# A change to a kernel

A Trainium2 kernel in Tile. Each change is traced through the code before it is run; then its result is given, and at the end why.

## The reference

~~~python
import numpy as np
def setup_inputs():
    batch, n_heads, seq_t, seq_s, channels = 8, 12, 512, 512, 64
    return {
        "x": np.random.randn(batch, n_heads, seq_t, channels).astype(np.float32),
        "y": np.random.randn(batch, n_heads, seq_s, channels).astype(np.float32),
    }
def reference(x: np.ndarray, y: np.ndarray) -> np.ndarray:
    return np.einsum('bhtc,bhsc->bhts', x, y).astype(np.float32)
import numpy as _np_drawn
_drawn = setup_inputs
def setup_inputs():
    _np_drawn.random.seed(105514959)
    return _drawn()
~~~

## The kernel

This version passes the check below.

~~~python
from contextlib import ExitStack
import concourse.bass as bass
import concourse.tile as tile
from concourse import bass_utils, mybir
from concourse._compat import with_exitstack
@with_exitstack
def kernel_body(
    ctx: ExitStack,
    tc: tile.TileContext,
    x: bass.AP,
    y: bass.AP,
    out: bass.AP,
):
    nc = tc.nc
    B, H, T, C = x.shape
    _, _, S, _ = y.shape
    P = 128
    G = 16
    Q = P // G
    R = T // Q
    NG = B * H // G
    NH = 2 * NG
    V = G // 4
    K = 8
    E = R // K
    D = 32
    SLOTS = 5
    TURNS = NH // 2
    fp32 = mybir.dt.float32
    bf16 = mybir.dt.bfloat16
    u32 = mybir.dt.uint32
    COPY = mybir.ActivationFunctionType.Copy
    assert C == 2 * D and S == T and R == 2 * D and Q * V == D
    xv = x.rearrange("b h t c -> (b h t c)").rearrange("(g p n) -> g p n", p=P, n=R * C)
    yv = y.rearrange("b h t c -> (b h t c)").rearrange("(g p n) -> g p n", p=P, n=R * C)
    ov = out.rearrange("b h t s -> (b h t s)").rearrange(
        "(o u h q n) -> o h q u n", u=2, h=V, q=Q * E, n=K * S
    )
    sb = ctx.enter_context(tc.tile_pool(name="sb", bufs=1))
    ps = ctx.enter_context(tc.tile_pool(name="ps", bufs=1, space=bass.MemoryType.PSUM))
    slots = [sb.tile([P, K * S], fp32, name=f"slot{i}") for i in range(SLOTS)]
    xks = [sb.tile([P, R, C], bf16, name=f"xk{i}") for i in range(NG - 1)]
    ybs = [[sb.tile([P, R // 2 * D], u32, name=f"yb{h}{i}") for i in range(NG - 1 + h)] for h in range(2)]
    xbs = [sb.tile([P, K * E * D], u32, name=f"xb{half}") for half in range(2)]
    xTs = [sb.tile([P, K * D * E], u32, name=f"xT{i}") for i in range(2)]
    yTs = [sb.tile([P, D * R // 2], u32, name=f"yT{i}") for i in range(2)]
    pms = [ps.tile([P, 4, S], fp32, name=f"pm{i}") for i in range(2)]
    engines = {"act": nc.scalar, "dve": nc.vector, "pool": nc.gpsimd, "pe": nc.tensor, "sp": nc.sync}
    sems, ticks, known, snaps, writer, readers = {}, {}, {e: {} for e in engines}, {}, {}, {}
    def need(name, points, known_by=None):
        best = {}
        for p, v in points:
            if known[name].get(p, 0) < v:
                best[p] = max(best.get(p, 0), v)
        for p, v in list(best.items()):
            if any(snaps[q, w].get(p, 0) >= v for q, w in best.items() if q != p):
                del best[p]
        if known_by is not None:
            assert all(p in dict(known_by) and v <= dict(known_by)[p] for p, v in best.items())
        for p, v in best.items():
            if known_by is None:
                engines[name].wait_ge(sems[p], v)
            known[name][p] = v
            for q, w in snaps[p, v].items():
                known[name][q] = max(known[name].get(q, 0), w)
    lanes = {"act": ("act", "ev"), "dve": ("dve", "tr")}
    def emit(name, make, reads=(), writes=(), dma=None, lane=None, known_by=None):
        points = [writer[r] for r in (*reads, *writes) if r in writer]
        points += [v for w in writes for v in readers.get(w, ())]
        if name == "pool" and name in ticks:
            points.append((name, ticks[name]))
        need(name, points, known_by)
        p, step = (lane or name, 1) if dma is None else (f"dma{dma}", 16)
        if p not in sems:
            sems[p] = tc.alloc_semaphore(p)
        if make is not None:
            make().then_inc(sems[p], step)
        at = (p, ticks.get(p, 0) + step)
        ticks[p] = at[1]
        snaps[at] = {**known[name], p: at[1]}
        if dma is None:
            for q in lanes.get(name, (name,)):
                snaps[at][q] = ticks.get(q, 0)
        for r in reads:
            readers.setdefault(r, []).append(at)
        for w in writes:
            writer[w], readers[w] = at, []
    made_slots, loaded = [], {}
    in_front = ["dve", "pool", "dve", "act"]
    def copy(name, dst, src, reads, writes):
        emit(
            name,
            lambda: nc.scalar.activation(dst, src, COPY)
            if name == "act"
            else engines[name].tensor_copy(dst, src),
            reads,
            writes,
        )
    def both(i):
        return [("slot", i, 0), ("slot", i, 1)]
    def slot():
        made_slots.append(len(made_slots) % SLOTS)
        return made_slots[-1]
    def load(n):
        i = loaded[n] = slot()
        emit(
            "sp",
            lambda: nc.sync.dma_start(slots[i], (yv if n % 2 else xv)[n // 2]),
            writes=both(i),
            dma=i,
        )
    def compress(n):
        i = loaded.pop(n)
        g = n // 2
        if n % 2 == 0:
            xk = g % (NG - 1)
            dst = xks[xk].rearrange("p r c -> p (r c)")
            copy("act", dst, slots[i], both(i), [("xk", xk)])
            return
        ys = slots[i].rearrange("p (r c) -> p r c", c=C)
        for half in range(2):
            b = g % (NG - 1 + half)
            yv2 = ybs[half][b].bitcast(bf16).rearrange("p (j c w) -> p j w c", j=R // 2, w=2)
            for ch in range(2):
                copy(
                    in_front[2 * half + ch],
                    yv2[ch * 64:(ch + 1) * 64],
                    ys[half * 64:(half + 1) * 64, :, ch * D:(ch + 1) * D].rearrange(
                        "p (j w) c -> p j w c", w=2
                    ),
                    both(i),
                    [("yb", half, b, ch)],
                )
    def mix(i, name, part):
        g, half = divmod(i, 2)
        ch, u = divmod(part, 2)
        lo = half * 64 + u * D
        xk = g % (NG - 1)
        xv2 = xbs[half].bitcast(bf16).rearrange("p (k e c u) -> p k e c u", k=K, e=E, u=2)
        copy(
            name,
            xv2[part * D:(part + 1) * D, :, :, :, u],
            xks[xk][lo:lo + D, :, ch * D:(ch + 1) * D].rearrange("p (e k) c -> p k e c", k=K),
            [("xk", xk)],
            [("xb", half, part)],
        )
    def transposes(i):
        g, half = divmod(i, 2)
        b = g % (NG - 1 + half)
        emit(
            "dve",
            lambda: nc.vector.transpose(
                xTs[half].rearrange("p (k r e) -> p k e r", k=K, e=E),
                xbs[half].rearrange("p (k e c) -> p k e c", k=K, e=E),
            ),
            [("xb", half, part) for part in range(4)],
            [("xT", half)],
        )
        emit(
            "dve",
            lambda: nc.vector.transpose(
                yTs[half].rearrange("p (r j) -> p j r", r=D),
                ybs[half][b].rearrange("p (j c) -> p j c", c=D),
            ),
            [("yb", half, b, ch) for ch in range(2)],
            [("yT", half)],
            lane="tr",
        )
    def products(o, k):
        evicted = 2 * o + k // 4 + 1
        emit("pe", None, [("xT", o // V % 2), ("yT", o // V % 2)], [("pm", k // 4)],
             known_by=[("ev", evicted), ("tr", o // V + 1)])
    def all_products():
        with nc.tensor.Fori(0, TURNS, 1) as t:
            for j in range(2 * V):
                half, h = divmod(j, V)
                xT = xTs[half].bitcast(bf16).rearrange("p (k h m) -> p k h m", k=K, h=V)
                yT = yTs[half].bitcast(bf16)
                if h == 0:
                    nc.tensor.wait_ge(sems["tr"], t * 2 + half + 1)
                for pm in range(2):
                    nc.tensor.wait_ge(sems["ev"], t * (4 * V) + 2 * j + pm + 1)
                    for b in range(4):
                        last = nc.tensor.matmul(
                            pms[pm][:, b, :], xT[:, 4 * pm + b, h, :], yT[:, h * S:(h + 1) * S],
                            start=True, stop=True,
                        )
                    last.then_inc(sems["pe"], 1)
    def store(o, s):
        i, h = divmod(o, V)
        emit(
            "sp",
            lambda: nc.sync.dma_start(ov[i, h], slots[s]),
            reads=both(s),
            dma=s,
        )
    def result(o, s):
        for k in range(0, K, 4):
            pm = k // 4
            products(o, k)
            emit(
                "act",
                lambda: nc.scalar.activation(
                    slots[s][:, k * S:(k + 4) * S], pms[pm].rearrange("p j s -> p (j s)"), COPY
                ),
                [("pm", pm)],
                [("slot", s, pm)],
                lane="ev",
            )
        store(o, s)
    def prepare(i):
        if i < NH:
            transposes(i)
        if i + 1 < NH:
            for part in range(4):
                mix(i + 1, "dve", part)
    with tc.tile_critical():
        sems["ev"] = tc.alloc_semaphore("ev")
        ticks["ev"] = 2
        nc.scalar.sem_inc(sems["ev"], 2)
        for g in range(SLOTS):
            load(g)
        for half, name in enumerate(("dve", "pool")):
            emit(
                name,
                lambda: engines[name].memset(xbs[half], 0.0),
                writes=[("xb", half, part) for part in range(4)],
            )
        front = []
        for n in range(2 * NG):
            if n == 11:
                result(3, slot())
            compress(n)
            mix(n // 4, "pool", n % 4)
            if n == 4:
                transposes(0)
            if n < 5:
                load(n + SLOTS)
            elif n in (6, 8):
                load(n // 2 + 7)
            elif n < 10:
                front.append(slot())
            if n > 7 and n < 11:
                result(n - 8, front[n - 8])
            if n == 9:
                transposes(1)
        prepare(2)
        for o in range(V, V * NH):
            result(o, slot())
            if o % V == V - 1:
                prepare(o // V + 2)
        all_products()
        for i, name in enumerate(("dve", "pool", "dve", "pool", "act")):
            need(name, [(f"dma{i}", ticks[f"dma{i}"])])
_INS = ['x', 'y']
_OUTS = [((8, 12, 512, 512), 'float32')]
def kernel(**inputs):
    import numpy as _np
    import concourse.bacc as _bacc
    import concourse.tile as _tile
    from concourse import mybir as _mybir
    from concourse.bass_utils import run_bass_kernel_spmd as _run
    nc = _bacc.Bacc("TRN2", target_bir_lowering=False, num_devices=1)
    arrays, args = {}, []
    for name in _INS:
        a = _np.ascontiguousarray(inputs[name])
        if a.dtype.kind in "iu":
            a = a.astype(_np.int64)
        arrays[f"in_{name}_dram"] = a
        args.append(nc.dram_tensor(f"in_{name}_dram", a.shape, _mybir.dt.from_np(a.dtype), kind="ExternalInput").ap())
    for i, (shape, dtype) in enumerate(_OUTS):
        dt = _mybir.dt.from_np(_np.dtype(dtype))
        args.append(nc.dram_tensor(f"out_{i}_dram", shape, dt, kind="ExternalOutput").ap())
    with _tile.TileContext(nc) as tc:
        kernel_body(tc, *args)
    r = _run(nc, [arrays], core_ids=[0])
    got = tuple(r.results[0][f"out_{i}_dram"] for i in range(len(_OUTS)))
    return got[0]
~~~

## The check

Each version is built for the chip and then run in the instruction-level simulator with its race detector on. The run must end, and the outputs must be finite and agree with the reference within bounds. A version can fail by a data race, a semaphore race, a deadlock, NaN or inf, wrong values, a read of memory that it has not written, or a refusal by the build. The simulator fills memory that was never written with NaN and refuses most reads of bytes that still belong to an earlier tile. Tile gives a tile its slot at its first write; tiles of one tag take their slots in the order in which the code first writes them, while other ready work may be reordered; a deadlock over slots is found when the kernel is built.

## Change 1, to the kernel above

~~~diff
--- before.py
+++ after.py
@@ -26,6 +26,7 @@
     D = 32
     SLOTS = 5
     TURNS = NH // 2
+    W = 2 * S
     fp32 = mybir.dt.float32
     bf16 = mybir.dt.bfloat16
     u32 = mybir.dt.uint32
@@ -186,11 +187,75 @@
                             start=True, stop=True,
                         )
                     last.then_inc(sems["pe"], 1)
+    def size(o):
+        return K * S - W if o == V * NH - 1 else K * S
+    def corner():
+        half, h = (NH - 1) % 2, V - 1
+        xT = xTs[half].bitcast(bf16).rearrange("p (k h m) -> p k h m", k=K, h=V)
+        yT = yTs[half].bitcast(bf16)
+        kept = [xks[1 + t].bitcast(fp32).rearrange("p r c -> p (r c)") for t in range(2)]
+        places = [(0, P, 96), (16, D, D)]
+        for t, name in enumerate(("act", "dve")):
+            lo, most, rows = places[t]
+            def make():
+                for j in range(2):
+                    for k in range(2):
+                        first = lo + j * D
+                        m = min(most, P - first)
+                        last = nc.tensor.matmul(
+                            pms[t][:m, 2 * j + k, :],
+                            xT[:, K - 2 + k, h, first:first + m],
+                            yT[:, h * S:(h + 1) * S],
+                            start=True, stop=True,
+                        )
+                return last
+            emit("pe", make, [("xT", half), ("yT", half)], [("pm", t)])
+            copy(
+                name, kept[t][:rows], pms[t].rearrange("p j s -> p (j s)")[:rows],
+                [("pm", t)], [("xk", 1 + t)],
+            )
+        dst = ov[NH - 1, h][:, :, K * S - W:].rearrange("(j e a) u n -> a u e j n", e=8, a=2)
+        dst4 = dst.rearrange("a u e j (c n) -> a u e c j n", c=4)
+        for i in range(4):
+            q, u = divmod(i, 2)
+            for eng, name, lo, hi, j in (("sp", "corner", 0, 4, 0), ("pool", "side", 5, 8, 0), ("pool", "side", 0, 8, 2)):
+                if hi - lo == 3:
+                    emit(
+                        "pool",
+                        lambda: nc.gpsimd.dma_start(
+                            xks[4][0:20:4, i, :D], xks[3][0:20:4, i, :D],
+                        ),
+                        reads=[("xk", 3)],
+                        writes=[("spare", i)],
+                        dma="side",
+                    )
+                base = D * j + i
+                emit(
+                    eng,
+                    lambda: engines[eng].dma_start(
+                        dst[q, u, lo:hi, j:j + 2],
+                        kept[0][base + 4 * lo:base + 4 * hi:4].rearrange("p (j n) -> p j n", j=2)
+                        if base + 4 * hi <= P else
+                        kept[0][base + 4 * lo:base + 4 * hi - 3:4].rearrange("p (j n) -> p j n", j=2),
+                    ),
+                    reads=[("xk", 1)],
+                    dma=name,
+                )
+            for j in range(2):
+                emit(
+                    "sp",
+                    lambda: nc.sync.dma_start(
+                        dst4[q, u, 4, :, j],
+                        kept[1][i:i + 1, j * W:(j + 1) * W].rearrange("p (c n) -> p c n", c=4),
+                    ),
+                    reads=[("xk", 2)],
+                    dma="corner",
+                )
     def store(o, s):
         i, h = divmod(o, V)
         emit(
             "sp",
-            lambda: nc.sync.dma_start(ov[i, h], slots[s]),
+            lambda: nc.sync.dma_start(ov[i, h][:, :, :size(o)], slots[s][:, :size(o)]),
             reads=both(s),
             dma=s,
         )
@@ -201,7 +266,9 @@
             emit(
                 "act",
                 lambda: nc.scalar.activation(
-                    slots[s][:, k * S:(k + 4) * S], pms[pm].rearrange("p j s -> p (j s)"), COPY
+                    slots[s][:, k * S:min((k + 4) * S, size(o))],
+                    pms[pm].rearrange("p j s -> p (j s)")[:, :min(4 * S, size(o) - k * S)],
+                    COPY,
                 ),
                 [("pm", pm)],
                 [("slot", s, pm)],
@@ -250,6 +317,8 @@
             if o % V == V - 1:
                 prepare(o // V + 2)
         all_products()
+        corner()
+        need("pool", [(d, ticks[d]) for d in ("dmaside", "dmacorner")])
         for i, name in enumerate(("dve", "pool", "dve", "pool", "act")):
             need(name, [(f"dma{i}", ticks[f"dma{i}"])])
 _INS = ['x', 'y']
~~~

### Trace

1. The hunks, in order.
- `W = 2 * S` = 1024, a width in fp32 columns.
- `size(o)` is 3072 for o = 47 and 4096 otherwise.
- `corner()` adds PE matmuls into `pms[0]` and `pms[1]`, copies on act and dve into `xks[1]` and `xks[2]` viewed as fp32, output DMAs on sp and pool under new semaphores `dmacorner` and `dmaside`, and small pool DMAs from `xks[3]` to `xks[4]` under the key `("spare", i)`.
- `store` and the eviction in `result` are cut to `size(o)`.
- The tail calls `corner()` and makes pool wait for both new semaphores.

2. Constants: NG = 6, NH = 12, V = 4, so o runs 0..47. `xks` has NG-1 = 5 tiles, 0 to 4, each 64*64 bf16 = 8192 bytes per partition. Bitcast to fp32 and flattened, that is 2048 columns, equal to `pms[t]` flattened (4*512). No tile is added, so space does not grow.

3. Truncated eviction, o = 47: k = 0 takes columns 0:2048 from 2048 of pm 0. k = 4 takes 2048:min(4096, 3072), 1024 columns, from `[:min(2048, 3072 - 2048)]`, also 1024. The store moves [64, 2, 3072] against [128, 3072], with equal element counts and the same order as before. Other o are unchanged. This closes.

4. Corner matmuls. `half` = 1, h = 3. For t = 0: j = 0 has first 0, m 128; j = 1 has first 32, m = min(128, 96) = 96. Banks 2j+k are 0..3 and `K - 2 + k` is 6, 7. So partition p of bank pair j holds row p+32j, columns 3072..4095. The copy reads rows 0..95, all written for both j. For t = 1: first is 16 and 48, m 32, and the copy reads 32 rows. No unwritten PSUM is read. Each matmul writes 512 fp32, one bank, with `start=True` and no accumulation.

5. Ordering for PE: does the new `emit("pe", make, ...)` wait properly after `all_products()`? The loop makes 6 turns * 8 * 2 = 96 increments of `pe`, and the 96 `products` calls brought `ticks["pe"]` to 96. The corner adds 97 and 98. Its points include the `ev` readers of `("pm", t)`, and without `known_by`, `need` issues real waits. `xT[1]` and `yT[1]` were last written by `transposes(11)`, which no later transpose overwrites. Closed by `readers.get(w, ())` in `emit`.

6. Does the copy into `kept[0]` = `xks[1]` overrun a reader? Key `("xk", 1)` was written by act for g = 1 and read by mixes 2 and 3; `writes=[("xk", 1 + t)]` collects those. `xks[2]` (mixes 4 and 5 on dve) is the same. The key matches the memory, so this is ordered.

7. Output addresses. `dst` is [a 2, u 2, e 8, j 4, n 1024], row 32j+4e+2a+u = 32j+4e+i. For i = 0: (0, 4, j 0) reads partitions 0, 4, 8, 12 with both j halves, giving rows 0..12 and 32..44. (5, 8, 0) reads 20, 24, 28. (0, 8, 2) reads 64..92, giving rows 64..92 and 96..124. For i = 3 the last is 95, within 96 rows. The e = 4 rows of j = 0, 1 come from `kept[1][i]`, rows 16+i and 48+i. Every row is covered once.

8. The conditional slice: base+4*hi <= P holds at i = 3, j = 2, where 67+32 = 99, so the second branch never matters. The two new DMA semaphores are waited on only at their totals at the end, so shared increments there are not intermediate waits.

9. The spare DMA: `xks[4][0:20:4, i, :D]` is written from `xks[3][0:20:4, i, :D]`, with `reads=[("xk", 3)]` and `writes=[("spare", i)]`. Question: who else touches the bytes of `xks[4]`, and under which key? `compress(8)` writes `dst = xks[xk]` for g = 4 on act under `("xk", 4)`. Mixes 8 and 9 read it under `("xk", 4)`. The key `("spare", i)` has no writer or reader before, so `emit` gathers nothing about `xk4`.

10. What does pool wait for before the spare at i = 0? The points are `writer[("xk", 3)]`, the act tick of `compress(6)`, and `("pool", ticks["pool"])`, its own last instruction. On pool, the act copy into `xks[1]` is needed only by the side DMAs, which come after this spare, so it holds back nothing here. The sp corner DMA before it is on another queue.

11. How late is pool's last earlier instruction? Pool runs the second memset, the ch = 1 copy of half 0 in each odd `compress`, and `mix(n // 4, "pool", n % 4)` for n = 0..11. The last is `mix(2, "pool", 3)` at n = 11. The main loop gives pool nothing, since `prepare` mixes on `"dve"`. So pool reaches the spare right after the front phase.

12. When do the `xk4` reads happen? `prepare(7)` calls `mix(8, "dve", part)`, and it is reached when `o // V + 2` is 7, at o = 23. `prepare(8)` gives `mix(9)` at o = 27. Both lie far behind the front phase on the dve queue, gated by results through `pm` evictions. Pool's waits lead back only to front work: its compress copies wait on loads and `transposes` of early buffers. No chain reaches `mix(8)`.

13. Do the bytes overlap? `mix(8)` with part 0 has half 0, lo 0, ch 0: it reads `xks[4][0:32, :, 0:32]`. The spare at i = 0 writes partitions 0, 4, 8, 12, 16, r = 0, c 0..31, wholly inside that. Thus a DMA write and a dve read of the same SBUF bytes have no semaphore between them. The Trainium skill's overview says engines run in parallel and synchronize only through semaphores; `tile_critical` leaves that to this code. The late position of `corner()` in Python gives no cross-engine order.

14. Spares i = 1..3 come after a side DMA on the pool queue that waited for the act corner copy, which waits on `pe` 97 after all products, so those are later than the mixes. Only i = 0 is exposed, and that is enough. Its source `xks[3]` is only read by others after `compress(6)`, and that part is ordered.

15. Ranking. The unordered spare write against the dve mixes of `xk4` exists on every schedule. It would also put group 3 data into group 4's x, which could give wrong values, but the race is met during the run, before any comparison. No hang is visible, since every wait has its increments, and no operand is plainly illegal. The forecast is a data race on `xks[4]`.

Verdict before the run: it fails with a data race (chance of passing: 4 in 100).

### Result

The version failed with a data race.

~~~text
RaceCondition: Single-core race (core 0)
READ(xk4_70) without proper synchronization with prior op WRITE(xk4_70) that updates dmaside to 16, but this READ only waited on dmaside >= 0. The prior op is SDMA packets on SWDGE queue 0 (qPoolDynamic) engines 0,1,2,3,4 (#0 on engine 0).
Prior Instruction I-778 :  PL DMACopy wait:S[pool]>=19 out=[dt.bfloat16@xk4_70_set:[[16384, 5], [1, 32]]] in=[dt.bfloat16@xk3_69_set:[[16384, 5], [1, 32]]] queue=qPoolDynamic mode=Copy oob_is_err=True cce_op=AluOpType.bypass single_packet=False ant_dge_precooked=False  update:S[dmaside]+=16
Current Instruction I-432 : DVE TensorCopy out=[dt.bfloat16@xb0_82_set:[[4096, 32], [2, 2048]]] in=[dt.bfloat16@xk4_70_set:[[4096, 32], [64, 8], [512, 8], [1, 32]]]  update:S[dve]++1
~~~

## Trying a fix

Steps 9 to 13 found this fault: I-778 is the spare write at i = 0, waiting only for pool 19, and I-432 is a dve mix reading xk4_70. Pool must first wait for the readers recorded under ("xk", 4); making that key a write would add intermediate dmaside waits.

~~~diff
--- before.py
+++ after.py
@@ -217,4 +217,5 @@
         dst = ov[NH - 1, h][:, :, K * S - W:].rearrange("(j e a) u n -> a u e j n", e=8, a=2)
         dst4 = dst.rearrange("a u e j (c n) -> a u e c j n", c=4)
+        need("pool", readers[("xk", 4)])
         for i in range(4):
             q, u = divmod(i, 2)
~~~

The recorded readers are the mixes 8 and 9 on dve, so pool waits for the last of their ticks before any spare is issued; those mixes follow the act write of the tile. No earlier dve work waits for the corner DMAs, so no cycle arises. Totals of dmaside and dmacorner stay as they were, each waited on only at its end. The remaining risk is an unrelated fault hidden behind this one, perhaps in the corner copies. Chance of passing: 88 in 100.

The patched version passed the check.

The run confirms that the added wait removes the reported race and that no second fault shows in the check; the patched version was not run on a chip. The patch cures the fault. It waits for every recorded reader of `xks[4]`, mix 9 included, though mix 9 reads no byte that the copies write, and it gives up a front-phase start of the first copy. The key `("spare", i)` stays, so a later user of `xks[4]` would find no record of these writes.

## Why change 1 failed

`emit` takes its waits from `writer` and `readers` of the keys it is given, and for pool also from its own last instruction, never from addresses. That rule comes from the kernel's own code. Before the change, act's writes and the mixes' reads of `xks[4]` were all booked as `("xk", 4)`, so `emit` related them.

A chip would be harmed (not run): the Trainium skill's overview says engines run in parallel and synchronize only through semaphores. Pool's copy in `compress(11)` waits for `load(11)`, which reuses the slot `compress(8)` read, so an early copy would replace fresh group 4 data.

The trace in hindsight. The forecast was right, and the failing run bears out steps 9 and 11 to 13. Step 14's reason for sparing copies 1 to 3 holds in the code: they follow a wait on pool for the act corner copy. The pass of the patched version supports steps 3, 4, 5 and 7 on the truncated eviction, the matmuls, the ordering and the output rows.

To carry over. When a change to a kernel with hand-kept dependency keys adds a write to an existing buffer, check that it is booked under the key its earlier writers and readers use, or waits for them; being late in program text orders nothing across engines.
